# Hybrid block: gated short convolution, state-space mixer and gated feed-forward network

A Trainium2 kernel in raw Bass, and a series of changes to it. Each change is traced through the code, then its result is given.

The kernel runs one block over 256 tokens: an RMS norm, a gated convolution branch and an eight-group state-space branch, a merged output projection with residual, and a gated feed-forward network. SP streams weight pieces through four slots. For each piece the scalar engine's `hi` makes a float32r high part, the vector engine's `lo` makes the remainder, and PE multiplies, counted by `weights_hi`, `weights_split` and `weights_used`. Each engine's `stream` hangs extra work on piece numbers: on the scalar and vector engines a step follows that piece's split, and on PE it comes before that piece's product. The eight PSUM banks are shared by projections, transposes and state-space products, and explicit semaphore counts alone order the engines.

## The inputs

The reference program's inputs, by name, type and shape:

~~~text
x: float32 [1, 256, 2048]
norm_mix_g: float32 [1, 2048]
w_in: float32 [1, 2048, 20544]
conv_a_w: float32 [1, 3, 2048]
w_out_a: float32 [1, 2048, 2048]
ssm_conv_w: float32 [1, 4, 6144]
ssm_conv_b: float32 [1, 6144]
dt_bias: float32 [1, 64]
a_log: float32 [1, 64]
d_skip: float32 [1, 64]
ssm_norm_g: float32 [1, 4096]
w_out_ssm: float32 [1, 4096, 2048]
w_o: float32 [1, 2048, 2048]
norm_ffn_g: float32 [1, 2048]
w_ffn_gate: float32 [1, 2048, 5632]
w_ffn_up: float32 [1, 2048, 5632]
w_ffn_down: float32 [1, 5632, 2048]
norm_final_g: float32 [2048]
~~~

## The kernel

This version passes the check below. Parts that the changes do not touch are left out, as marked.

~~~python
import concourse.bass as bass
from concourse import mybir
from contextlib import ExitStack
import numpy as np
FP32 = mybir.dt.float32
FP32R = mybir.dt.float32r
ALU = mybir.AluOpType
ACT = mybir.ActivationFunctionType
P = 128
D_MODEL = 2048
SEQ = 256
EPS = 1e-6
D_INNER = 2 * D_MODEL
HEAD_DIM = 64
HEADS = D_INNER // HEAD_DIM
GROUPS = 8
HEADS_G = HEADS // GROUPS
STATE = 128
CONV_DIM = D_INNER + 2 * GROUPS * STATE
CONV_K = 4
CONV_A_K = 3
D_FF = -(-(8 * D_MODEL) // (3 * 256)) * 256
OFF_GATE_A = 0
OFF_GATE_B = D_MODEL
OFF_A = 2 * D_MODEL
OFF_Z = OFF_A + 3 * D_MODEL
OFF_XBC = OFF_Z + D_INNER
OFF_DT = OFF_XBC + CONV_DIM
COLS = 512
TILES = COLS // P
WARM_UP = 32
KP = 2
SLOTS = 4
CHUNKS = SEQ // P
KD = D_MODEL // P
KF = D_FF // P
NP_D = KD // KP
NP_I = 2 * KD // KP
NP_F = KF // KP
BLK_D = D_MODEL // COLS
BLK_F = D_FF // COLS
DVE_COLS = 5 * D_MODEL // 8
CONV_TILES = CONV_DIM // P
PC_CONV_W = 0
PC_CONV_B = PC_CONV_W + CONV_K * CONV_TILES
PC_MIX_G = PC_CONV_B + CONV_TILES
PC_CONV_A = PC_MIX_G + KD
PC_SSM_G = PC_CONV_A + CONV_A_K * KD
PC_FFN_G = PC_SSM_G + 2 * KD
PC_ALL = PC_FFN_G + KD
PC_TABLES = -(-PC_ALL // P)
N_BC = 0
N_G = N_BC + 4 * NP_D
N_OS = N_G + GROUPS * 2 * NP_D
N_A = N_OS + BLK_D * (NP_D + NP_I)
N_OA = N_A + BLK_D * 3 * NP_D
N_O = N_OA + BLK_D * 2 * NP_D
N_F = N_O + BLK_D * NP_D
N_DN = N_F + BLK_F * 2 * NP_D
N_END = N_DN + BLK_D * NP_F
def hybrid_block_kernel(nc, x, norm_mix_g, w_in, conv_a_w, w_out_a, ssm_conv_w, ssm_conv_b, dt_bias,
# ... lines 62 to 64 left out
    with ctx:
        KIB = 1024
        BASE = -(-nc.sbuf_base // 64) * 64
# ... lines 68 to 74 left out
        Q, R, CO, W = 80, 168, 184, 189
# ... lines 76 to 107 left out
        S = Q + 64
# ... lines 109 to 145 left out
        ps = ctx.enter_context(nc.psum_tensor("ps", [P, 8, 512], FP32))
        def sem(name):
            return ctx.enter_context(nc.semaphore(name))
# ... lines 149 to 206 left out
        def _(sp):
# ... lines 208 to 248 left out
            for c in range(CHUNKS):
                sp.dma_start(x_res[:, c, :], x_v[:, c, :]).then_inc(x2_landed, 16)
            sp.dma_start(final_b[:, :], norm_final_g.partition_broadcast(P)).then_inc(final_landed, 16)
            with sp.Fori(1, BLK_D) as i:
                load_block(N_O + i * NP_D, w_o[0], NP_D, i * COLS)
# ... lines 254 to 261 left out
            for c in range(CHUNKS):
                sp.wait_ge(fin_ready[c], 2)
                sp.dma_start(out_v[:, c, :], y_out[:, c, :]).then_inc(out_stored, 16)
            sp.wait_ge(out_stored, 16 * CHUNKS)
        @block.gpsimd
        def _(pool):
            nc.gpsimd.memset(zero[:, :], 0.0).then_inc(zero_set, 1)
            nc.gpsimd.memset(ident[:, :], 0.0).then_inc(masks_set, 1)
            nc.gpsimd.memset(upto[:, :], 1.0).then_inc(masks_set, 1)
            nc.gpsimd.memset(after_f[:, :], 1.0).then_inc(masks_set, 1)
# ... lines 272 to 274 left out
                                    base=0, pattern=[[-1, P]], channel_multiplier=1).then_inc(masks_ready, 1)
            nc.gpsimd.affine_select(out=upto[:, :], in_=upto[:, :], compare_op=ALU.is_ge, fill=0.0,
                                    base=0, pattern=[[1, P]], channel_multiplier=-1).then_inc(masks_ready, 1)
            nc.gpsimd.affine_select(out=after_f[:, :], in_=after_f[:, :], compare_op=ALU.is_gt, fill=0.0,
                                    base=0, pattern=[[-1, P]], channel_multiplier=1).then_inc(masks_ready, 1)
            pool.wait_ge(weights_used, N_A)
            nc.gpsimd.memset(a_pre[:, :, 0:CONV_A_K - 1], 0.0).then_inc(pads_zero, 1)
        @block.scalar
        def _(act):
            def hi(n, c):
                s = c % SLOTS
                act.wait_ge(weights_landed[s], (n - s) * (16 // SLOTS) + 16)
                if not (isinstance(n, int) and n < SLOTS):
                    act.wait_ge(weights_used, n - (SLOTS - 1))
                nc.scalar.activation(w_hi[s][:, :, :], raw[s][:, :, :], ACT.Copy).then_inc(weights_hi, 1)
            def stream(n0, pieces, steps):
                for c in range(pieces):
                    hi(n0 + c, c)
                    for f in steps.get(c, []):
                        f()
            def both(a, b):
                return {k: a.get(k, []) + b.get(k, []) for k in sorted(set(a) | set(b))}
            act.wait_ge(zero_set, 1)
            nc.scalar.activation(root[:, :], zero[:, :], ACT.Sqrt).then_inc(root_ready, 1)
            for c in range(CHUNKS):
                act.wait_ge(x_landed[c], 16)
                nc.scalar.activation(x_nrm[:, c, :], x_tok[:, c, :], ACT.Square, accum_out=row_sum[:, c:c + 1])\
                    .then_inc(nrm_sum, 1)
                act.wait_ge(nrm_ms, c + 1)
                nc.scalar.activation(row_rms[:, c:c + 1], row_ms[:, c:c + 1], ACT.Sqrt).then_inc(nrm_rms, 1)
            def norm_hi(b):
                def f():
                    act.wait_ge(params_ready, 1)
                    act.wait_ge(nrm_t, b + 1)
                    for j in range(2):
                        t = 2 * b + j
                        nc.scalar.activation(normed[:, t, 0, :], ps[:, b, j * SEQ:(j + 1) * SEQ], ACT.Copy,
                                             scale=params[:, PC_MIX_G + t:PC_MIX_G + t + 1]).then_inc(nrm_hi, 1)
                return f
            def dt_weights():
                act.wait_ge(dtw_landed, 16)
                nc.scalar.activation(dtw_hi[:, :, :], dtw_raw[:, :, :], ACT.Copy).then_inc(dtw_hi_ok, 1)
                act.wait_ge(heads_landed, 48)
                nc.scalar.activation(anow_b[:, :], alog_b[:, :], ACT.Exp).then_inc(heads_exp, 1)
            def keep_dt_half():
                act.wait_ge(dt_sums, 1)
                nc.scalar.activation(dt_half[:, :], ps[0:HEADS, 7, SEQ:2 * SEQ], ACT.Copy).then_inc(dt_half_kept, 1)
            def dt_exponential():
                act.wait_ge(dt_step, 3)
                nc.scalar.activation(dt_tmp[3][:, :], dt_tmp[2][:, :], ACT.Exp).then_inc(dt_exp, 1)
            def decays():
                act.wait_ge(cs_ready, 1)
                nc.scalar.activation(dec_end[:, :], ps[:, 7, 0:HEADS], ACT.Exp).then_inc(decays_ready, 1)
                nc.scalar.activation(dec_in[:, :], ps[:, 7, HEADS:2 * HEADS], ACT.Exp).then_inc(decays_ready, 1)
            def copy_block(q, used, bank):
                def f():
                    act.wait_ge(weights_used, used)
                    if not (isinstance(q, int) and q == 0):
                        act.wait_ge(conv_taps, q * 12)
                    else:
                        act.wait_ge(pads_zero, 1)
                    nc.scalar.activation(x_pre[:, :, CONV_K - 1:CONV_K - 1 + SEQ], blk2(bank), ACT.Copy)\
                        .then_inc(acc_copied, 1)
                return f
            def conv_first_tap(q, tile):
                def f():
                    act.wait_ge(acc_copied, q + 1)
                    if not (isinstance(q, int) and q == 0):
                        act.wait_ge(conv_act, q)
                    if not isinstance(q, int):
                        act.wait_ge(x_t, 2 * (q - 4))
                    for m in range(TILES):
                        nc.scalar.activation(
                            x_conv[:, m, :], x_pre[:, m, CONV_K - 1:CONV_K - 1 + SEQ], ACT.Identity,
                            scale=params[:, bass.ds(tile + (PC_CONV_W + (CONV_K - 1) * CONV_TILES + m), 1)],
                            bias=params[:, bass.ds(tile + (PC_CONV_B + m), 1)]).then_inc(conv_first, 1)
                return f
            def conv_silu(q, dst):
                def f():
                    act.wait_ge(conv_taps, (q + 1) * 12)
                    if isinstance(q, int) and q in (2, 3):
                        act.wait_ge(cb_ready, 1)
                    nc.scalar.activation(dst[:, :, :], x_conv[:, :, :], ACT.Silu).then_inc(conv_act, 1)
                return f
            def keep_b(i):
                def f():
                    act.wait_ge(b_t, i + 1)
                    nc.scalar.activation(b_first[:, TILES * i:TILES * (i + 1), :].rearrange("p g n -> p (g n)"),
                                         ps[:, 6, :], ACT.Copy).then_inc(b_kept, 1)
                return f
            def keep_c(i):
                def f():
                    act.wait_ge(conv_act, 2 * i + 2)
                    nc.scalar.activation(c_last[:, TILES * i:TILES * (i + 1), :], c_feat[:, :, P:2 * P],
                                         ACT.Copy).then_inc(c_kept, 1)
                return f
            B_TILE, C_TILE = D_INNER // P, D_INNER // P + GROUPS
            def c_steps(i):
                n = N_BC + (2 * i + 2) * NP_D
                return {1: [keep_b(i), copy_block(2 * i + 1, n, 4)],
                        2: [conv_first_tap(2 * i + 1, C_TILE + TILES * i)],
                        5: [conv_silu(2 * i + 1, c_feat), keep_c(i)]}
            for i in range(2):
                n = N_BC + 2 * i * NP_D
                steps = {9: [copy_block(2 * i, n + NP_D, 0)],
                         10: [conv_first_tap(2 * i, B_TILE + TILES * i)],
                         13: [conv_silu(2 * i, b_feat)]}
                if i == 0:
                    steps |= {c: [norm_hi(0), norm_hi(1)] if c == 0 else [norm_hi(c + 1)] for c in range(7)}
                    steps = both(steps, {6: [dt_weights], 10: [keep_dt_half], 14: [dt_exponential]})
                else:
                    steps = both(steps, both(c_steps(0), {3: [decays]}))
                stream(n, 2 * NP_D, steps)
            def now(g):
                def f():
                    act.wait_ge(c_kept, 2)
                    act.wait_ge(b_kept, 2)
                    if not (isinstance(g, int) and g == 0):
                        act.wait_ge(y_second, g)
                    nc.scalar.activation(b_now[:, :], b_first[:, bass.ds(g, 1), :].rearrange("p a n -> p (a n)"),
                                         ACT.Copy).then_inc(now_kept, 1)
                    nc.scalar.activation(c_now[:, :], c_last[:, bass.ds(g, 1), :].rearrange("p a n -> p (a n)"),
                                         ACT.Copy).then_inc(now_kept, 1)
                return f
            def keep_z(g, used):
                def f():
                    act.wait_ge(weights_used, used)
                    if not (isinstance(g, int) and g == 0):
                        act.wait_ge(g_sq, 2 * g)
                    nc.scalar.activation(z_act[:, :, :], ps[:, 4:6, :], ACT.Silu).then_inc(z_kept, 1)
                return f
            def seg_exponential(g, b):
                def f():
                    act.wait_ge(seg_ready, 4 * g + b + 1)
                    if not (isinstance(g, int) and g == 0):
                        act.wait_ge(y_first if b < 2 else y_second, g)
                    nc.scalar.activation(mix[:, b, :, :].rearrange("p h l -> p (h l)"), ps[:, 2 + b % 2, :],
                                         ACT.Exp).then_inc(seg_exp, 1)
                return f
            def keep_state(g):
                def f():
                    act.wait_ge(y_first, g + 1)
                    if not (isinstance(g, int) and g == 0):
                        act.wait_ge(y_second, g)
                    nc.scalar.activation(state_sb[:, :], ps[:, 6, :], ACT.Copy).then_inc(state_kept, 1)
                return f
            def group_squares(g):
                def f():
                    for c in range(CHUNKS):
                        act.wait_ge(y_sum, 6 * g + 6)
                        nc.scalar.activation(z_act[:, c, :], y[:, c, :], ACT.Square,
                                             accum_out=grp_sum[:, c:c + 1]).then_inc(g_sq, 1)
                return f
            def group_root(g):
                def f():
                    act.wait_ge(g_ms, g + 1)
                    nc.scalar.activation(grp_rms[:, :], grp_ms[:, :], ACT.Sqrt).then_inc(g_rms, 1)
                return f
            def keep_yz_hi(g):
                def f():
                    for m in range(TILES):
                        act.wait_ge(yz_t, 2 * g + m // 2 + 1)
                        nc.scalar.activation(
                            yz[:, bass.ds(TILES * g + m, 1), 0, :].rearrange("p a t -> p (a t)"),
                            ps[:, 6 + m // 2, (m % 2) * SEQ:(m % 2 + 1) * SEQ],
                            ACT.Copy, scale=params[:, bass.ds(TILES * g + (PC_SSM_G + m), 1)]).then_inc(yz_hi, 1)
                return f
            def own_steps(g):
                n = N_G + g * (2 * NP_D)
                return {5: [seg_exponential(g, 0)], 8: [seg_exponential(g, 1)], 11: [seg_exponential(g, 2)],
                        13: [seg_exponential(g, 3)],
                        9: [copy_block(g + 4, n + NP_D, 0)],
                        10: [conv_first_tap(g + 4, g * TILES)],
                        14: [conv_silu(g + 4, x_conv)]}
            def last_steps(g):
                n = N_G + g * (2 * NP_D)
                return {1: [now(g)], 2: [keep_z(g, n + 2 * NP_D)], 5: [keep_state(g)], 9: [group_squares(g)],
                        10: [group_root(g)], 14: [keep_yz_hi(g)]}
            stream(N_G, 2 * NP_D, both(c_steps(1), own_steps(0)))
            with act.Fori(0, GROUPS - 1) as g:
                stream((N_G + 2 * NP_D) + g * (2 * NP_D), 2 * NP_D, both(last_steps(g), own_steps(g + 1)))
            def gate(func, used, n_freed, freed, scale=None):
                def f():
                    act.wait_ge(weights_used, used)
                    if n_freed is not None:
                        act.wait_ge(freed, n_freed)
                    if scale is None:
                        nc.scalar.activation(gate_val[:, :, :], ps[:, 0:2, :], func).then_inc(gate_done, 1)
                        return
                    act.wait_ge(h_rstd, 1)
                    for t in range(CHUNKS):
                        ins = nc.scalar.activation(gate_val[:, t, :], ps[:, t, :], func, scale=scale[:, t:t + 1])
                    ins.then_inc(gate_done, 1)
                return f
            def keep_hi(dst, i, v):
                def f():
                    act.wait_ge(val_t, v + 1)
                    nc.scalar.activation(dst[:, bass.ds(TILES * i, TILES), 0, :], blk2(4), ACT.Copy)\
                        .then_inc(out_hi, 1)
# ... lines 474 to 481 left out
                def f():
                    act.wait_ge(weights_used, N_A + NP_D + i * (3 * NP_D))
                    if not first:
                        act.wait_ge(ch_done, i)
                    nc.scalar.activation(a_c[:, :, :], ps[:, 0:2, :], ACT.Copy).then_inc(ac_kept, 1)
# ... lines 487 to 506 left out
                def f():
                    act.wait_ge(weights_used, N_A + 3 * NP_D + i * (3 * NP_D))
                    act.wait_ge(ch_t, i + 1)
                    nc.scalar.activation(a_tok[:, :, :], ps[:, 4:6, :], ACT.Copy).then_inc(b_tok_kept, 1)
                return f
            def keep_a_hi(i):
                def f():
                    act.wait_ge(a_done, i + 1)
                    nc.scalar.activation(ya[:, bass.ds(TILES * i, TILES), 0, :], a_val[:, :, :], ACT.Copy)\
                        .then_inc(a_hi, 1)
# ... lines 517 to 533 left out
                def f():
                    for t in range(CHUNKS):
                        act.wait_ge(h_sum, 2 * c + t + 1)
                        if not (isinstance(c, int) and c == 0 and t == 0):
                            act.wait_ge(h_sq, 2 * c + t)
                        nc.scalar.activation(junk[:, :], h_tok[:, t, bass.ds(c * COLS, COLS)], ACT.Square,
                                             accum_out=row_part[:, t, bass.ds(c, 1)]).then_inc(h_sq, 1)
                return f
            def keep_h_hi(c):
                def f():
                    for m in range(TILES):
                        act.wait_ge(h_t, 2 * c + m // 2 + 1)
                        nc.scalar.activation(
                            normed[:, bass.ds(TILES * c + m, 1), 0, :].rearrange("p a t -> p (a t)"),
                            ps[:, 6 + m // 2, (m % 2) * SEQ:(m % 2 + 1) * SEQ], ACT.Copy,
                            scale=params[:, bass.ds(TILES * c + (PC_FFN_G + m), 1)]).then_inc(h_hi, 1)
# ... lines 550 to 555 left out
            def h_root():
                act.wait_ge(h_ms, 1)
                nc.scalar.activation(row_rms[:, :], row_ms[:, :], ACT.Sqrt).then_inc(h_rms, 1)
            def f_own(i, first=False):
                n = N_F + i * (2 * NP_D)
# ... lines 561 to 563 left out
            with act.Fori(0, BLK_F - 1) as i:
                stream((N_F + 2 * NP_D) + i * (2 * NP_D), 2 * NP_D,
                       both({5: [keep_hi(ff, i, i + BLK_D)]}, f_own(i + 1)))
            def d_squares(c):
                def f():
                    for t in range(CHUNKS):
                        square_h(c, t)
                return f
            def square_h(c, t):
                act.wait_ge(d_summed, 2 * c + t + 1)
                act.wait_ge(h_sq, 2 * BLK_D)
                if c or t:
                    act.wait_ge(d_sq, 2 * c + t)
                nc.scalar.activation(junk[:, :], h_tok[:, t, c * COLS:(c + 1) * COLS], ACT.Square,
                                     accum_out=row_part[:, t, c:c + 1]).then_inc(d_sq, 1)
            stream(N_DN, 2 * NP_F, {5: [keep_hi(ff, BLK_F - 1, BLK_D + BLK_F - 1)], NP_F + 3: [d_squares(0)]})
            stream(N_DN + 2 * NP_F, 2 * NP_F, {3: [d_squares(1)], NP_F + 3: [d_squares(2)]})
            nc.scalar.activation(root[:, :], zero[:, :], ACT.Sqrt)
            for t in range(CHUNKS):
                square_h(BLK_D - 1, t)
                act.wait_ge(h_ms, t + 2)
                nc.scalar.activation(row_rms[:, t:t + 1], row_ms[:, t:t + 1], ACT.Sqrt).then_inc(h_rms, 1)
                act.wait_ge(h_rstd, t + 2)
                act.wait_ge(d_gained, 2 * (BLK_D - 1) + t + 1)
                nc.scalar.activation(y_out[:, t, DVE_COLS:], y_out[:, t, DVE_COLS:], ACT.Copy, scale=row_rstd[:, t:t + 1])\
                    .then_inc(fin_ready[t], 1)
        @block.vector
        def _(dve):
            def lo(n, c):
                s = c % SLOTS
                dve.wait_ge(weights_hi, n + 1)
                nc.vector.tensor_tensor(w_lo[s][:, :, :], raw[s][:, :, :], w_hi[s][:, :, :].bitcast(FP32),
                                        ALU.subtract).then_inc(weights_split, 1)
            def stream(n0, pieces, steps):
                for c in range(pieces):
                    lo(n0 + c, c)
                    for f in steps.get(c, []):
                        f()
            def both(a, b):
                return {k: a.get(k, []) + b.get(k, []) for k in sorted(set(a) | set(b))}
            dve.wait_ge(masks_ready, 3)
            nc.vector.tensor_copy(after[:, :], after_f[:, :]).then_inc(after_ready, 1)
            for c in range(CHUNKS):
                dve.wait_ge(nrm_sum, c + 1)
                nc.vector.tensor_scalar(row_ms[:, c:c + 1], row_sum[:, c:c + 1], 1.0 / D_MODEL, EPS, ALU.mult, ALU.add)\
                    .then_inc(nrm_ms, 1)
                dve.wait_ge(nrm_rms, c + 1)
                nc.vector.reciprocal(row_rstd[:, c:c + 1], row_rms[:, c:c + 1]).then_inc(nrm_rstd, 1)
                dve.wait_ge(nrm_rstd, c + 1)
                nc.vector.tensor_scalar(x_nrm[:, c, :], x_tok[:, c, :], row_rstd[:, c:c + 1], None, ALU.mult)\
                    .then_inc(nrm_scaled, 1)
            dve.wait_ge(params_t, 1)
            nc.vector.tensor_copy(params[:, :], ps[:, 7, 0:PC_ALL]).then_inc(params_ready, 1)
            dve.wait_ge(params_ready, 1)
            def norm_lo(b):
                def f():
                    dve.wait_ge(nrm_hi, 2 * b + 2)
                    for j in range(2):
                        t = 2 * b + j
                        nc.vector.scalar_tensor_tensor(
                            out=normed[:, t, 1, :], in0=ps[:, b, j * SEQ:(j + 1) * SEQ],
                            scalar=params[:, PC_MIX_G + t:PC_MIX_G + t + 1], in1=normed[:, t, 0, :].bitcast(FP32),
                            op0=ALU.mult, op1=ALU.subtract).then_inc(nrm_lo, 1)
                return f
            def dt_weights():
                dve.wait_ge(dtw_hi_ok, 1)
                nc.vector.tensor_tensor(dtw_lo[:, :, :], dtw_raw[:, :, :], dtw_hi[:, :, :].bitcast(FP32),
                                        ALU.subtract).then_inc(dtw_ready, 1)
            def keep_dt_cols():
                dve.wait_ge(dt_half_kept, 1)
                nc.vector.tensor_tensor(dt_cols[:, :], ps[0:HEADS, 7, 0:SEQ], dt_half[:, :], ALU.add)\
                    .then_inc(dt_cols_kept, 1)
            def dt_link(ins):
                ins.then_inc(dt_step, 1)
# ... lines 638 to 645 left out
            def dt_argument():
                dve.wait_ge(dt_raw, 1)
                dve.wait_ge(heads_landed, 48)
                dt_link(nc.vector.tensor_tensor(by_chunk(v[:, :]), by_chunk(ps[:, 6, 0:CHUNKS * HEADS]),
                                                over_chunks(bias_b[:, :]), ALU.add))
# ... lines 651 to 674 left out
            def conv_tap(q, tile, j):
                def f():
                    before = 12 * q + 4 * (CONV_K - 2 - j)
                    for m in range(TILES):
# ... lines 679 to 682 left out
                        nc.vector.scalar_tensor_tensor(
                            out=x_conv[:, m, :], in0=x_pre[:, m, j:j + SEQ],
                            scalar=params[:, bass.ds(tile + (PC_CONV_W + j * CONV_TILES + m), 1)],
                            in1=x_conv[:, m, :], op0=ALU.mult, op1=ALU.add).then_inc(conv_taps, 1)
                return f
            def keep_cb(i):
                def f():
                    dve.wait_ge(cb_ready, i + 1)
                    for c in range(CHUNKS):
                        nc.vector.tensor_tensor(cb[:, TILES * i:TILES * (i + 1), c, :],
                                                ps[:, 6 + c, :].rearrange("p (g l) -> p g l", l=P),
                                                upto[:, :].unsqueeze(1).to_broadcast([P, TILES, P]), ALU.mult)\
                            .then_inc(cb_kept, 1)
                return f
            B_TILE, C_TILE = D_INNER // P, D_INNER // P + GROUPS
            def conv_steps(q, tile, s):
                return {s: [conv_tap(q, tile, 2)], s + 1: [conv_tap(q, tile, 1)], s + 2: [conv_tap(q, tile, 0)]}
            def c_steps(i):
                return both(conv_steps(2 * i + 1, C_TILE + TILES * i, 2), {11 if i else 9: [keep_cb(i)]})
            for i in range(2):
                steps = conv_steps(2 * i, B_TILE + TILES * i, 10)
                if i == 0:
                    steps = both(steps, {c: [norm_lo(0), norm_lo(1)] if c == 0 else [norm_lo(c + 1)]
                                         for c in range(7)})
                    steps = both(steps, {6: [dt_weights], 10: [keep_dt_cols], 13: [dt_argument], 15: [dt_rest]})
                else:
                    steps = both(steps, c_steps(0))
                stream(N_BC + 2 * i * NP_D, 2 * NP_D, steps)
            def seg_input(g, b):
                c, h = b // 2, HEADS_G * g + 4 * (b % 2)
                def f():
                    if not (isinstance(g, int) and g == 0 and b == 0):
                        dve.wait_ge(seg_ready, 4 * g + b)
# ... lines 716 to 722 left out
                return f
            def seg_mix(g, b):
                def f():
                    dve.wait_ge(seg_exp, 4 * g + b + 1)
                    nc.vector.tensor_tensor(
                        mix[:, b, :, :], mix[:, b, :, :],
                        cb[:, bass.ds(g, 1), b // 2, :].to_broadcast([P, 4, P]), ALU.mult).then_inc(mix_ready, 1)
                return f
# ... lines 731 to 748 left out
            def sum_first(g):
                def f():
                    dve.wait_ge(y_first, g + 1)
                    nc.vector.tensor_tensor(y[:, 0, :], y[:, 0, :], ps[:, 7, :], ALU.add).then_inc(y_sum, 1)
                return f
# ... lines 754 to 768 left out
            def group_mean(g):
                def f():
                    dve.wait_ge(g_sq, 2 * g + 2)
                    nc.vector.tensor_scalar(grp_ms[:, :], grp_sum[:, :], 1.0 / COLS, EPS, ALU.mult, ALU.add)\
                        .then_inc(g_ms, 1)
                return f
            def group_scale(g):
                def f():
                    dve.wait_ge(g_rms, g + 1)
                    nc.vector.reciprocal(grp_rstd[:, :], grp_rms[:, :]).then_inc(g_rstd, 1)
                    dve.wait_ge(g_rstd, g + 1)
                    for c in range(CHUNKS):
                        nc.vector.tensor_scalar(y[:, c, :], y[:, c, :], grp_rstd[:, c:c + 1], None, ALU.mult)\
                            .then_inc(g_scaled, 1)
                return f
            def keep_yz_lo(g):
                def f():
                    for m in range(TILES):
                        dve.wait_ge(yz_hi, 4 * g + 2 * (m // 2) + 2)
                        nc.vector.scalar_tensor_tensor(
                            out=yz[:, bass.ds(TILES * g + m, 1), 1, :].rearrange("p a t -> p (a t)"),
                            in0=ps[:, 6 + m // 2, (m % 2) * SEQ:(m % 2 + 1) * SEQ],
                            scalar=params[:, bass.ds(TILES * g + (PC_SSM_G + m), 1)],
                            in1=yz[:, bass.ds(TILES * g + m, 1), 0, :].rearrange("p a t -> p (a t)").bitcast(FP32),
                            op0=ALU.mult, op1=ALU.subtract).then_inc(yz_lo, 1)
                return f
            def own_steps(g):
                seg = {s: [seg_input(g, b)] for b, s in enumerate((2, 5, 8, 10))}
                mixes = {s: [seg_mix(g, b)] for b, s in enumerate((5, 8, 11, 14))}
                return both(both(mixes, seg), conv_steps(g + 4, g * TILES, 10))
            def last_steps(g):
                return {1: [prepare_x(g)], 5: [sum_first(g)], 8: [sum_second(g)], 9: [group_mean(g)],
                        10: [group_scale(g)], 14: [keep_yz_lo(g)]}
            stream(N_G, 2 * NP_D, both(c_steps(1), own_steps(0)))
            with dve.Fori(0, GROUPS - 1) as g:
                stream((N_G + 2 * NP_D) + g * (2 * NP_D), 2 * NP_D, both(last_steps(g), own_steps(g + 1)))
            def keep_lo(dst, i, v):
                def f():
                    dve.wait_ge(out_hi, v + 1)
                    nc.vector.tensor_tensor(dst[:, bass.ds(TILES * i, TILES), 1, :], blk2(4),
                                            dst[:, bass.ds(TILES * i, TILES), 0, :].bitcast(FP32), ALU.subtract)\
                        .then_inc(out_lo, 1)
                return f
            def keep_merged_b(i):
                def f():
                    dve.wait_ge(weights_used, N_OS + (NP_D + NP_I) + i * (NP_D + NP_I))
                    dve.wait_ge(gate_done, i + 1)
                    nc.vector.tensor_tensor(merged_b[:, :, bass.ds(COLS * i, COLS)], ps[:, 2:4, :],
                                            gate_val[:, :, :], ALU.mult).then_inc(mb_done, 1)
# ... lines 818 to 822 left out
                def f():
                    dve.wait_ge(weights_used, N_A + 2 * NP_D + i * (3 * NP_D))
                    dve.wait_ge(ac_kept, i + 1)
                    if not first:
                        dve.wait_ge(a_b_t, i)
                    nc.vector.tensor_tensor(a_tok[:, :, :], ps[:, 2:4, :], a_c[:, :, :], ALU.mult).then_inc(ch_done, 1)
# ... lines 829 to 842 left out
                def f():
                    dve.wait_ge(a_b_t, i + 1)
                    dve.wait_ge(a_taps, 8 * i + 8)
                    if not first:
                        dve.wait_ge(a_lo, i)
                        dve.wait_ge(a_hi, i)
                    nc.vector.tensor_tensor(a_val[:, :, :], blk2(6), a_conv[:, :, :], ALU.mult).then_inc(a_done, 1)
                return f
            def keep_a_lo(i):
                def f():
                    dve.wait_ge(a_hi, i + 1)
                    nc.vector.tensor_tensor(ya[:, bass.ds(TILES * i, TILES), 1, :], a_val[:, :, :],
                                            ya[:, bass.ds(TILES * i, TILES), 0, :].bitcast(FP32), ALU.subtract)\
                        .then_inc(a_lo, 1)
# ... lines 857 to 884 left out
                def f():
                    dve.wait_ge(weights_used, N_O + NP_D + c * NP_D)
                    dve.wait_ge(x2_landed, 16 * CHUNKS)
                    bank = 2 * (c % 2) if isinstance(c, int) else None
                    for t in range(CHUNKS):
                        nc.vector.tensor_tensor(h_tok[:, t, bass.ds(c * COLS, COLS)], ps[:, bank + t, :],
                                                x_res[:, t, bass.ds(c * COLS, COLS)], ALU.add).then_inc(h_sum, 1)
                return f
            def keep_h_lo(c):
                def f():
                    for m in range(TILES):
                        dve.wait_ge(h_hi, 4 * c + 2 * (m // 2) + 2)
                        nc.vector.scalar_tensor_tensor(
                            out=normed[:, TILES * c + m, 1, :],
                            in0=ps[:, 6 + m // 2, (m % 2) * SEQ:(m % 2 + 1) * SEQ],
                            scalar=params[:, PC_FFN_G + TILES * c + m:PC_FFN_G + TILES * c + m + 1],
                            in1=normed[:, TILES * c + m, 0, :].bitcast(FP32),
                            op0=ALU.mult, op1=ALU.subtract).then_inc(h_lo, 1)
# ... lines 903 to 936 left out
                def f():
                    dve.wait_ge(weights_used, N_DN + (c + 1) * NP_F)
                    for t in range(CHUNKS):
                        add_down(c, t)
# ... lines 941 to 945 left out
                def f():
                    dve.wait_ge(final_landed, 16)
                    for t in range(CHUNKS):
                        apply_gain(c, t)
# ... lines 950 to 968 left out
        def _(pe):
            def features(src, k0, bank, c, k_all):
# ... lines 971 to 985 left out
                return f
            def tokens(src, k0, bank, c, k_all, tiles=range(CHUNKS)):
                def f():
                    s = c % SLOTS
# ... lines 990 to 999 left out
                return f
            def stream(n0, products, steps):
                for c, multiply in enumerate(products):
                    for f in steps.get(c, []):
                        f()
                    pe.wait_ge(weights_split, n0 + c + 1)
                    multiply().then_inc(weights_used, 1)
            def both(a, b):
                return {k: a.get(k, []) + b.get(k, []) for k in sorted(set(a) | set(b))}
            def feature_block(src, bank, pieces, c0=0):
                return [features(src, c0 * KP, bank, c0 + c, pieces * KP) for c in range(pieces)]
            def token_block(src, bank, pieces, c0=0):
                return [(lambda c=c: tokens(src, c * KP, bank, c0 + c, pieces * KP)()) for c in range(pieces)]
            def wait(s, v):
                return lambda: pe.wait_ge(s, v)
            pe.wait_ge(masks_ready, 3)
            for _ in range(WARM_UP):
                nc.tensor.transpose(ps[:, 7, 0:P], ident[:, :], ident[:, :])
            for c in range(CHUNKS):
                pe.wait_ge(nrm_scaled, c + 1)
                for b in range(KD // 2 if c else KD // 2 - 1):
                    if b == KD // 2 - 1:
                        pe.wait_ge(params_ready, 1)
                    for j in range(2):
                        for cc in ([c] if b < 7 else range(CHUNKS)):
                            t = 2 * b + j
                            last = nc.tensor.transpose(ps[:, b, j * SEQ + cc * P:j * SEQ + (cc + 1) * P],
                                                       x_nrm[:, cc, t * P:(t + 1) * P], ident[:, :])
                    if c == CHUNKS - 1:
                        last.then_inc(nrm_t, 1)
                if c == 0:
                    pe.wait_ge(rows_landed, 16 * len(parameter_loads))
                    for j in range(PC_TABLES):
                        n = min(P, PC_ALL - j * P)
                        last = nc.tensor.transpose(ps[:, 7, j * P:j * P + n], par_rows[0:n, j, :], ident[0:n, 0:n])
                    last.then_inc(params_t, 1)
            def project_dt():
                pe.wait_ge(dtw_ready, 1)
# ... lines 1038 to 1043 left out
            def transpose_dt():
# ... lines 1045 to 1048 left out
                last.then_inc(dt_raw, 1)
            def running_sums():
                pe.wait_ge(dt_step, 20)
                nc.tensor.matmul(ps[:, 7, 0:HEADS], after_f[:, :], loga[:, 0, :], start=True, stop=True)
                nc.tensor.matmul(ps[:, 7, HEADS:2 * HEADS], upto[:, :], loga[:, 1, :], start=True, stop=True)\
                    .then_inc(cs_ready, 1)
            def transpose_b(i):
                def f():
                    pe.wait_ge(conv_act, 2 * i + 1)
                    pe.wait_ge(*((cb_kept, 2) if i else (dt_step, 1)))
                    for m in range(TILES):
                        last = nc.tensor.transpose(ps[:, 6, m * P:(m + 1) * P], b_feat[:, m, 0:P], ident[:, :])
                    last.then_inc(b_t, 1)
                return f
            def multiply_cb(i):
                def f():
                    pe.wait_ge(conv_act, 2 * i + 2)
                    pe.wait_ge(b_kept, i + 1)
                    pe.wait_ge(decays_ready, 2)
                    for c in range(CHUNKS):
                        for m in range(TILES):
                            last = nc.tensor.matmul(ps[:, 6 + c, m * P:(m + 1) * P], b_feat[:, m, c * P:(c + 1) * P],
                                                    c_feat[:, m, c * P:(c + 1) * P], start=True, stop=True)
                    last.then_inc(cb_ready, 1)
                return f
            for i in range(2):
                steps = {15: [transpose_b(i)]}
                if i == 0:
                    steps |= {c: [wait(nrm_lo, max(4, 2 * c + 2))] for c in range(8)}
                    steps |= {8: [project_dt], 11: [transpose_dt]}
                else:
                    steps |= {0: [wait(acc_copied, 1)], 1: [running_sums], 7: [multiply_cb(0)], 8: [wait(acc_copied, 2)]}
                stream(N_BC + 2 * i * NP_D,
                       feature_block(normed, 0, NP_D) + feature_block(normed, 4, NP_D, NP_D), steps)
            def segment(g, b):
                def f():
                    pe.wait_ge(seg_in, 8 * g + 2 * b + 2)
                    if not (isinstance(g, int) and g == 0 and b < 2):
                        pe.wait_ge(seg_exp, 4 * g + b - 1)
                    else:
                        pe.wait_ge(after_ready, 1)
# ... lines 1090 to 1113 left out
                def f():
                    pe.wait_ge(xprep, 5 * g + 5)
                    pe.wait_ge(now_kept, 2 * g + 2)
                    pe.wait_ge(mix_ready, 4 * g + 2)
                    nc.tensor.matmul(ps[:, 6, :], b_now[:, :], xdec[:, :], start=True, stop=True)
                    own_products(0).then_inc(y_first, 1)
                return f
            def second_chunk(g):
                def f():
                    pe.wait_ge(state_kept, g + 1)
                    pe.wait_ge(y_sum, 6 * g + 1)
                    pe.wait_ge(mix_ready, 4 * g + 4)
                    nc.tensor.matmul(ps[:, 6, :], c_now[:, :], state_sb[:, :], start=True, stop=True)
                    own_products(1).then_inc(y_second, 1)
                return f
            def transpose_yz(g):
                def f():
                    pe.wait_ge(g_scaled, 2 * g + 2)
                    for b in range(2):
                        for j in range(2):
                            for c in range(CHUNKS):
                                m = 2 * b + j
                                last = nc.tensor.transpose(ps[:, 6 + b, j * SEQ + c * P:j * SEQ + (c + 1) * P],
                                                           y[:, c, m * P:(m + 1) * P], ident[:, :])
                        last.then_inc(yz_t, 1)
                return f
            def own_steps(g):
                steps = {s: [segment(g, b)] for b, s in enumerate((3, 6, 9, 11))}
                return both(steps, {0: [wait(acc_copied, 3 if isinstance(g, int) else g + 4)],
                                    15: [transpose_x(g)]})
            def last_steps(g):
                return {3: [first_chunk(g)], 6: [second_chunk(g)], 12: [transpose_yz(g)]}
            group_products = feature_block(normed, 0, NP_D) + token_block(normed, 4, NP_D, NP_D)
            stream(N_G, group_products, both(own_steps(0), {8: [wait(acc_copied, 4)], 10: [multiply_cb(1)]}))
            with pe.Fori(0, GROUPS - 1) as g:
                stream((N_G + 2 * NP_D) + g * (2 * NP_D), group_products,
                       both(both(last_steps(g), own_steps(g + 1)), {8: [wait(z_kept, g + 1)]}))
            def transpose_value(v, src, bank, ready, first, freed, done, steps_free=1):
                def f():
                    pe.wait_ge(ready, v + 1)
                    if not first:
                        pe.wait_ge(freed, steps_free * v)
                    for m in range(TILES):
# ... lines 1157 to 1163 left out
            stream(N_OS, os_products,
                   both(last_steps(GROUPS - 1),
                        {0: [wait(acc_copied, 4 + GROUPS)],
                         8: [wait(seg_exp, 4 * GROUPS)],
                         NP_D + NP_I - KP: [wait(yz_lo, 4 * GROUPS)]}))
            with pe.Fori(0, BLK_D - 1) as i:
                stream((N_OS + NP_D + NP_I) + i * (NP_D + NP_I), os_products,
                       {0: [wait(gate_done, i + 1)], 8: [wait(mb_done, i + 1)]})
            def transpose_ch(i, first=False):
                def f():
                    if not first:
                        pe.wait_ge(a_done, i)
                    transpose_value(i, a_tok, 6, ch_done, True, None, ch_t)()
                return f
            def transpose_b_part(i):
                def f():
                    pe.wait_ge(a_pre_kept, i + 1)
                    transpose_value(i, a_tok, 6, b_tok_kept, True, None, a_b_t)()
# ... lines 1182 to 1241 left out
_INS = ["x", "norm_mix_g", "w_in", "conv_a_w", "w_out_a", "ssm_conv_w", "ssm_conv_b", "dt_bias", "a_log", "d_skip",
        "ssm_norm_g", "w_out_ssm", "w_o", "norm_ffn_g", "w_ffn_gate", "w_ffn_up", "w_ffn_down", "norm_final_g"]
_OUTS = [((1, SEQ, D_MODEL), "float32")]
def kernel(**inputs):
# ... lines 1246 to 1251 left out
    for name in _INS:
        a = _np.ascontiguousarray(inputs[name])
        arrays[f"in_{name}_dram"] = a
        args.append(nc.dram_tensor(f"in_{name}_dram", a.shape, _mybir.dt.from_np(a.dtype), kind="ExternalInput").ap())
    for i, (shape, dtype) in enumerate(_OUTS):
        dt = _mybir.dt.from_np(_np.dtype(dtype))
        args.append(nc.dram_tensor(f"out_{i}_dram", shape, dt, kind="ExternalOutput").ap())
# ... lines 1259 to 1262 left out
~~~

## The check

Each version is built for the chip and then run in the instruction-level simulator with its race detector on. The run must end, and the outputs must be finite and agree with the reference within bounds. A version can fail by a data race (a PSUM bank conflict among them), a semaphore race, a deadlock, NaN or inf, wrong values, a read of memory that it has not written, or a refusal by the build. The simulator fills memory that was never written with NaN and refuses most reads of bytes that still belong to an earlier tile.

## Change 1, to the kernel above

~~~diff
--- before.py
+++ after.py
@@ -28,7 +28,6 @@
 OFF_DT = OFF_XBC + CONV_DIM
 COLS = 512
 TILES = COLS // P
-WARM_UP = 32
 KP = 2
 SLOTS = 4
 CHUNKS = SEQ // P
@@ -442,10 +441,10 @@
             def own_steps(g):
                 n = N_G + g * (2 * NP_D)
                 return {5: [seg_exponential(g, 0)], 8: [seg_exponential(g, 1)], 11: [seg_exponential(g, 2)],
-                        13: [seg_exponential(g, 3)],
+                        14: [seg_exponential(g, 3)],
                         9: [copy_block(g + 4, n + NP_D, 0)],
                         10: [conv_first_tap(g + 4, g * TILES)],
-                        14: [conv_silu(g + 4, x_conv)]}
+                        13: [conv_silu(g + 4, x_conv)]}
             def last_steps(g):
                 n = N_G + g * (2 * NP_D)
                 return {1: [now(g)], 2: [keep_z(g, n + 2 * NP_D)], 5: [keep_state(g)], 9: [group_squares(g)],
@@ -612,8 +611,9 @@
                 dve.wait_ge(nrm_rstd, c + 1)
                 nc.vector.tensor_scalar(x_nrm[:, c, :], x_tok[:, c, :], row_rstd[:, c:c + 1], None, ALU.mult)\
                     .then_inc(nrm_scaled, 1)
-            dve.wait_ge(params_t, 1)
-            nc.vector.tensor_copy(params[:, :], ps[:, 7, 0:PC_ALL]).then_inc(params_ready, 1)
+                if c == 0:
+                    dve.wait_ge(params_t, 1)
+                    nc.vector.tensor_copy(params[:, :], ps[:, 7, 0:PC_ALL]).then_inc(params_ready, 1)
             dve.wait_ge(params_ready, 1)
             def norm_lo(b):
                 def f():
@@ -698,7 +698,7 @@
             def conv_steps(q, tile, s):
                 return {s: [conv_tap(q, tile, 2)], s + 1: [conv_tap(q, tile, 1)], s + 2: [conv_tap(q, tile, 0)]}
             def c_steps(i):
-                return both(conv_steps(2 * i + 1, C_TILE + TILES * i, 2), {11 if i else 9: [keep_cb(i)]})
+                return both(conv_steps(2 * i + 1, C_TILE + TILES * i, 2), {9: [keep_cb(i)]})
             for i in range(2):
                 steps = conv_steps(2 * i, B_TILE + TILES * i, 10)
                 if i == 0:
@@ -793,8 +793,8 @@
                             op0=ALU.mult, op1=ALU.subtract).then_inc(yz_lo, 1)
                 return f
             def own_steps(g):
-                seg = {s: [seg_input(g, b)] for b, s in enumerate((2, 5, 8, 10))}
-                mixes = {s: [seg_mix(g, b)] for b, s in enumerate((5, 8, 11, 14))}
+                seg = {2 + 3 * b: [seg_input(g, b)] for b in range(4)}
+                mixes = {5 + 3 * b: [seg_mix(g, b)] for b in range(4)}
                 return both(both(mixes, seg), conv_steps(g + 4, g * TILES, 10))
             def last_steps(g):
                 return {1: [prepare_x(g)], 5: [sum_first(g)], 8: [sum_second(g)], 9: [group_mean(g)],
@@ -1013,13 +1013,11 @@
             def wait(s, v):
                 return lambda: pe.wait_ge(s, v)
             pe.wait_ge(masks_ready, 3)
-            for _ in range(WARM_UP):
-                nc.tensor.transpose(ps[:, 7, 0:P], ident[:, :], ident[:, :])
             for c in range(CHUNKS):
                 pe.wait_ge(nrm_scaled, c + 1)
+                if c == CHUNKS - 1:
+                    pe.wait_ge(params_ready, 1)
                 for b in range(KD // 2 if c else KD // 2 - 1):
-                    if b == KD // 2 - 1:
-                        pe.wait_ge(params_ready, 1)
                     for j in range(2):
                         for cc in ([c] if b < 7 else range(CHUNKS)):
                             t = 2 * b + j
@@ -1074,7 +1072,7 @@
             for i in range(2):
                 steps = {15: [transpose_b(i)]}
                 if i == 0:
-                    steps |= {c: [wait(nrm_lo, max(4, 2 * c + 2))] for c in range(8)}
+                    steps |= {c: [wait(nrm_lo, 2 * c + 2)] for c in range(8)}
                     steps |= {8: [project_dt], 11: [transpose_dt]}
                 else:
                     steps |= {0: [wait(acc_copied, 1)], 1: [running_sums], 7: [multiply_cb(0)], 8: [wait(acc_copied, 2)]}
@@ -1138,13 +1136,12 @@
                         last.then_inc(yz_t, 1)
                 return f
             def own_steps(g):
-                steps = {s: [segment(g, b)] for b, s in enumerate((3, 6, 9, 11))}
-                return both(steps, {0: [wait(acc_copied, 3 if isinstance(g, int) else g + 4)],
-                                    15: [transpose_x(g)]})
+                steps = {3 + 3 * b: [segment(g, b)] for b in range(4)}
+                return both(steps, {0: [wait(acc_copied, g + 4)], 15: [transpose_x(g)]})
             def last_steps(g):
                 return {3: [first_chunk(g)], 6: [second_chunk(g)], 12: [transpose_yz(g)]}
             group_products = feature_block(normed, 0, NP_D) + token_block(normed, 4, NP_D, NP_D)
-            stream(N_G, group_products, both(own_steps(0), {8: [wait(acc_copied, 4)], 10: [multiply_cb(1)]}))
+            stream(N_G, group_products, both(own_steps(0), {7: [multiply_cb(1)], 8: [wait(acc_copied, 4)]}))
             with pe.Fori(0, GROUPS - 1) as g:
                 stream((N_G + 2 * NP_D) + g * (2 * NP_D), group_products,
                        both(both(last_steps(g), own_steps(g + 1)), {8: [wait(z_kept, g + 1)]}))
~~~

The change removes the PE warm-up, moves the `params` copy between the two normalisation passes, respaces the `segment`, `seg_mix`, `conv_silu` and `multiply_cb(1)` steps, and makes the first product wait for `nrm_lo` at 2. Two things are to be checked: whether banks 6 and 7 are free when `multiply_cb(1)` writes them, and whether `norm_lo(1)` has read bank 1 before the first product writes it.

`multiply_cb(1)` writes `ps[:, 6 + c, ...]`, banks 6 and 7, now at step 7 of the `N_G` stream. `keep_cb(0)` read both banks earlier and raised `cb_kept` to 2, which PE awaited in `transpose_b(1)`. That transpose refilled bank 6, `keep_b(1)` read it, and `multiply_cb(1)` waits for `b_kept` at 2. Both banks are free.

A feature block of 512 columns by 256 tokens is 1,024 fp32 per partition, so the first product writes banks 0 and 1. Bank 1 holds the transposes that `norm_hi(1)` and `norm_lo(1)` read. Piece 0 now waits for `nrm_lo` at 2·0 + 2 = 2 and for `weights_split` at 1. `norm_lo(0)` alone brings 2, having waited for `nrm_hi` at 2, which is `norm_hi(0)`. The split rests on `hi(0, 0)`, issued before `norm_hi(0)`.

So no wait puts the two scalar `Copy` reads of `norm_hi(1)` before PE's write of bank 1. The Trainium skill's page "PSUM — Partial Sum Buffer" states that such a pair is not arbitrated: it raises an error and corrupts data.

Verdict: it fails with a data race.

Result: the version failed with a data race.

~~~text
PsumBankConflict: PSUM bank conflict (core 0): PE WRITE(ps) and the earlier Activation READ(ps) both use PSUM bank 1, partitions 0-31, and nothing orders them: the earlier instruction is Activation instruction #10 and engine PE is only synchronized with Activation instructions through #8. Two engines may not access one 2048-byte PSUM bank within the same 32-partition quadrant at the same time, reads included and whether or not their bytes overlap (here partitions 0-127 on Activation and 0-127 on PE): the bank is one single-ported RAM per partition and the hardware does not arbitrate. On trn2 the NEFF runs to completion and NRT reports TRAINIUM_NC_ERROR_TYPE_PSUM_COLLISION (NRT_EXEC_COMPLETED_WITH_ERR, code 1004), a colliding read can return corrupted data and a colliding Activation or DVE write is mostly dropped; measured for every pairing of a PE write, an Activation read or write and a DVE read or write in one block, clean across quadrants and across banks. Order the two with a semaphore wait, or put them on different banks. (neuron-cc's scheduler fences such pairs, in a pass concourse does not run; Tile serializes the accesses to each PSUM bank.)
[cut]
~~~

## Change 2, to the kernel above

~~~diff
--- before.py
+++ after.py
@@ -28,7 +28,6 @@
 OFF_DT = OFF_XBC + CONV_DIM
 COLS = 512
 TILES = COLS // P
-WARM_UP = 32
 KP = 2
 SLOTS = 4
 CHUNKS = SEQ // P
@@ -442,10 +441,10 @@
             def own_steps(g):
                 n = N_G + g * (2 * NP_D)
                 return {5: [seg_exponential(g, 0)], 8: [seg_exponential(g, 1)], 11: [seg_exponential(g, 2)],
-                        13: [seg_exponential(g, 3)],
+                        14: [seg_exponential(g, 3)],
                         9: [copy_block(g + 4, n + NP_D, 0)],
                         10: [conv_first_tap(g + 4, g * TILES)],
-                        14: [conv_silu(g + 4, x_conv)]}
+                        13: [conv_silu(g + 4, x_conv)]}
             def last_steps(g):
                 n = N_G + g * (2 * NP_D)
                 return {1: [now(g)], 2: [keep_z(g, n + 2 * NP_D)], 5: [keep_state(g)], 9: [group_squares(g)],
@@ -612,8 +611,9 @@
                 dve.wait_ge(nrm_rstd, c + 1)
                 nc.vector.tensor_scalar(x_nrm[:, c, :], x_tok[:, c, :], row_rstd[:, c:c + 1], None, ALU.mult)\
                     .then_inc(nrm_scaled, 1)
-            dve.wait_ge(params_t, 1)
-            nc.vector.tensor_copy(params[:, :], ps[:, 7, 0:PC_ALL]).then_inc(params_ready, 1)
+                if c == 0:
+                    dve.wait_ge(params_t, 1)
+                    nc.vector.tensor_copy(params[:, :], ps[:, 7, 0:PC_ALL]).then_inc(params_ready, 1)
             dve.wait_ge(params_ready, 1)
             def norm_lo(b):
                 def f():
@@ -698,7 +698,7 @@
             def conv_steps(q, tile, s):
                 return {s: [conv_tap(q, tile, 2)], s + 1: [conv_tap(q, tile, 1)], s + 2: [conv_tap(q, tile, 0)]}
             def c_steps(i):
-                return both(conv_steps(2 * i + 1, C_TILE + TILES * i, 2), {11 if i else 9: [keep_cb(i)]})
+                return both(conv_steps(2 * i + 1, C_TILE + TILES * i, 2), {9: [keep_cb(i)]})
             for i in range(2):
                 steps = conv_steps(2 * i, B_TILE + TILES * i, 10)
                 if i == 0:
@@ -793,8 +793,8 @@
                             op0=ALU.mult, op1=ALU.subtract).then_inc(yz_lo, 1)
                 return f
             def own_steps(g):
-                seg = {s: [seg_input(g, b)] for b, s in enumerate((2, 5, 8, 10))}
-                mixes = {s: [seg_mix(g, b)] for b, s in enumerate((5, 8, 11, 14))}
+                seg = {2 + 3 * b: [seg_input(g, b)] for b in range(4)}
+                mixes = {5 + 3 * b: [seg_mix(g, b)] for b in range(4)}
                 return both(both(mixes, seg), conv_steps(g + 4, g * TILES, 10))
             def last_steps(g):
                 return {1: [prepare_x(g)], 5: [sum_first(g)], 8: [sum_second(g)], 9: [group_mean(g)],
@@ -1013,13 +1013,11 @@
             def wait(s, v):
                 return lambda: pe.wait_ge(s, v)
             pe.wait_ge(masks_ready, 3)
-            for _ in range(WARM_UP):
-                nc.tensor.transpose(ps[:, 7, 0:P], ident[:, :], ident[:, :])
             for c in range(CHUNKS):
                 pe.wait_ge(nrm_scaled, c + 1)
+                if c == CHUNKS - 1:
+                    pe.wait_ge(params_ready, 1)
                 for b in range(KD // 2 if c else KD // 2 - 1):
-                    if b == KD // 2 - 1:
-                        pe.wait_ge(params_ready, 1)
                     for j in range(2):
                         for cc in ([c] if b < 7 else range(CHUNKS)):
                             t = 2 * b + j
@@ -1138,13 +1136,12 @@
                         last.then_inc(yz_t, 1)
                 return f
             def own_steps(g):
-                steps = {s: [segment(g, b)] for b, s in enumerate((3, 6, 9, 11))}
-                return both(steps, {0: [wait(acc_copied, 3 if isinstance(g, int) else g + 4)],
-                                    15: [transpose_x(g)]})
+                steps = {3 + 3 * b: [segment(g, b)] for b in range(4)}
+                return both(steps, {0: [wait(acc_copied, g + 4)], 15: [transpose_x(g)]})
             def last_steps(g):
                 return {3: [first_chunk(g)], 6: [second_chunk(g)], 12: [transpose_yz(g)]}
             group_products = feature_block(normed, 0, NP_D) + token_block(normed, 4, NP_D, NP_D)
-            stream(N_G, group_products, both(own_steps(0), {8: [wait(acc_copied, 4)], 10: [multiply_cb(1)]}))
+            stream(N_G, group_products, both(own_steps(0), {7: [multiply_cb(1)], 8: [wait(acc_copied, 4)]}))
             with pe.Fori(0, GROUPS - 1) as g:
                 stream((N_G + 2 * NP_D) + g * (2 * NP_D), group_products,
                        both(both(last_steps(g), own_steps(g + 1)), {8: [wait(z_kept, g + 1)]}))
~~~

The change removes the PE warm-up, copies `params` between the two normalisation passes, and respaces the `segment`, `seg_mix`, `conv_silu`, `keep_cb(1)` and `multiply_cb(1)` steps. Two things are to be checked: whether `params` is copied out of bank 7 before PE writes that bank again, and whether each wait in the respaced group steps is met by work that does not itself stand behind that wait.

In pass c = 0 PE writes its chunk's columns of banks 0 to 6, then writes the parameter transposes to bank 7: 128 + 128 + 96 = 352 columns, all of `PC_ALL`, so nothing rests on the warm-up. The vector engine raises `nrm_scaled` to 1 before it waits for `params_t`, so PE can reach those transposes. In pass c = 1 PE waits for `params_ready` at 1 before any write, and bank 7 is written at b = 7. The copy comes first.

`segment` at PE steps 3, 6, 9, 12 takes `seg_input` from vector steps 2, 5, 8, 11. `seg_exponential` at scalar steps 5, 8, 11, 14 follows it, and `seg_mix` stands at the same vector steps behind `lo`, with PE already past. `conv_silu` at 13 follows the taps of 10 to 12. `keep_cb(1)` at 9 takes PE step 7, whose `conv_act` of 4 needs scalar step 5 and vector steps 2 to 4. PE's step 0 wait for `acc_copied` at 4 is met by `copy_block(3, ...)` at scalar step 1, which needs `weights_used` at 32 and `conv_taps` at 36 and stands behind `keep_b(1)`, which needs `b_t` at 2, all from the stream before.

Verdict: it passes the check.

Result: the version passed the check.

## Change 3, on top of change 2

~~~diff
--- before.py
+++ after.py
@@ -280,6 +280,10 @@
             nc.gpsimd.memset(a_pre[:, :, 0:CONV_A_K - 1], 0.0).then_inc(pads_zero, 1)
         @block.scalar
         def _(act):
+            for dst, src in parameter_loads:
+                act.dma_start(dst, src).then_inc(rows_landed, 16)
+            for dst, src in ((bias_b, dt_bias), (alog_b, a_log), (skip_b, d_skip)):
+                act.dma_start(dst[:, :], src[0].partition_broadcast(P)).then_inc(heads_landed, 16)
             def hi(n, c):
                 s = c % SLOTS
                 act.wait_ge(weights_landed[s], (n - s) * (16 // SLOTS) + 16)
@@ -299,11 +303,12 @@
                 act.wait_ge(x_landed[c], 16)
                 nc.scalar.activation(x_nrm[:, c, :], x_tok[:, c, :], ACT.Square, accum_out=row_sum[:, c:c + 1])\
                     .then_inc(nrm_sum, 1)
+            for c in range(CHUNKS):
                 act.wait_ge(nrm_ms, c + 1)
                 nc.scalar.activation(row_rms[:, c:c + 1], row_ms[:, c:c + 1], ACT.Sqrt).then_inc(nrm_rms, 1)
+            act.wait_ge(params_ready, 1)
             def norm_hi(b):
                 def f():
-                    act.wait_ge(params_ready, 1)
                     act.wait_ge(nrm_t, b + 1)
                     for j in range(2):
                         t = 2 * b + j
~~~

The change issues the `parameter_loads` and head-vector DMAs at the start of the scalar block, splits the Square and Sqrt loops, and waits for `params_ready` once before `norm_hi`. Two things are to be checked: whether the awaited counts of `rows_landed` and `heads_landed` cover every DMA that writes the buffers then read, and whether the split loops can pass `nrm_ms` and `params_ready` without a cycle.

In the version it starts from, PE gets past `pe.wait_ge(rows_landed, 16 * len(parameter_loads))` and the scalar engine past `act.wait_ge(heads_landed, 48)`, so those loads are already issued there, and by no line of the scalar block. The diff adds a second set and removes none. `rows_landed` now totals 32 per entry and `heads_landed` 96, against unchanged waits for half.

The added loads open the scalar block with no wait before them, and their targets include `par_rows`, which the existing loads also write. The Trainium skill's page "DMA: Bandwidth & Descriptors" states that only a waited completion count orders two DMAs. Here two writes of the same `par_rows` bytes are unordered. Nor is PE's wait sound: increments from both sets can make up its count while some row has landed from neither.

The split loops are harmless. Both Squares need only `x_landed`; the vector engine's c = 0 turn needs `nrm_rms` at 1, then `params_t`, and the scalar engine has issued both Sqrts before it waits for `params_ready`. The double write of `par_rows` is a race.

Verdict: it fails with a data race.

Result: the version failed with a data race.

~~~text
RaceCondition: Single-core race (core 0)
WRITE(par_rows_80) without proper synchronization with prior op WRITE(par_rows_80) that updates rows_landed to 16, but this WRITE only waited on rows_landed >= 0. Both are SDMA packets (numbered per (queue, engine) ring, over the whole run, in the order their producers registered them): prior is packets on HWDGE queue of Activation (qActDynamicHW) engines 0,1,2,3,4,5,6,7,8,9,10,11,12,13,14,15 (#0 on engine 0); current is packets on HWDGE queue of SP (qSPDynamicHW) engines 0,1,2,3,4,5,6,7,8,9,10,11,12,13,14,15 (#2 on engine 0): different DMA queues, and nothing but a waited semaphore orders pac [cut]
[cut]
~~~

## Change 4, to the kernel above

~~~diff
--- before.py
+++ after.py
@@ -371,9 +371,9 @@
             B_TILE, C_TILE = D_INNER // P, D_INNER // P + GROUPS
             def c_steps(i):
                 n = N_BC + (2 * i + 2) * NP_D
-                return {1: [keep_b(i), copy_block(2 * i + 1, n, 4)],
-                        2: [conv_first_tap(2 * i + 1, C_TILE + TILES * i)],
-                        5: [conv_silu(2 * i + 1, c_feat), keep_c(i)]}
+                return {1: [keep_b(i)], 2: [copy_block(2 * i + 1, n, 4)],
+                        3: [conv_first_tap(2 * i + 1, C_TILE + TILES * i)],
+                        7: [conv_silu(2 * i + 1, c_feat), keep_c(i)]}
             for i in range(2):
                 n = N_BC + 2 * i * NP_D
                 steps = {9: [copy_block(2 * i, n + NP_D, 0)],
@@ -1077,7 +1077,7 @@
                     steps |= {c: [wait(nrm_lo, max(4, 2 * c + 2))] for c in range(8)}
                     steps |= {8: [project_dt], 11: [transpose_dt]}
                 else:
-                    steps |= {0: [wait(acc_copied, 1)], 1: [running_sums], 7: [multiply_cb(0)], 8: [wait(acc_copied, 2)]}
+                    steps |= {0: [wait(acc_copied, 1)], 1: [running_sums], 9: [multiply_cb(0)], 8: [wait(acc_copied, 2)]}
                 stream(N_BC + 2 * i * NP_D,
                        feature_block(normed, 0, NP_D) + feature_block(normed, 4, NP_D, NP_D), steps)
             def segment(g, b):
~~~

The change moves the scalar engine's `copy_block`, `conv_first_tap`, `conv_silu` and `keep_c` in `c_steps` to later pieces, and PE's `multiply_cb(0)` from step 7 to 9. Two things are to be checked: whether `conv_tap` at vector step 2 can receive `conv_first` from scalar step 3 without a cycle, and whether `keep_cb(0)` at vector step 9 can receive `cb_ready` from PE step 9.

`NP_D` is 8, so `c_steps(0)` runs in the stream that starts at piece 16. Scalar step 3 begins with `hi(19, 3)`, which waits for `weights_used` at 16, and slot 3 last held piece 15. `copy_block(1, 16, 4)` at step 2 needs `weights_used` at 16 and `conv_taps` at 12. All of this belongs to the stream before. `conv_first_tap` stands ahead of `decays` in the list and waits on the scalar engine's own counts. The scalar engine therefore issues the first taps while the vector engine stands at step 2. `c_steps(1)` repeats this from piece 32, with `weights_used` at 32.

PE's `stream` calls a step before it waits for that piece's split, so step 9 needs `weights_split` at 25, from vector step 8. `multiply_cb(0)` waits for `b_kept` at 1 from scalar step 1, `decays_ready` at 2 from step 3, and `conv_act` at 2 from step 7. The last needs `conv_taps` at 24 from vector steps 2 to 4, and `hi(23, 7)` needs `weights_used` at 20. None of these stands behind vector step 9, so `keep_cb(0)` receives `cb_ready`.

Verdict: it passes the check.

Result: the version passed the check.

## Change 5, on top of change 4

~~~diff
--- before.py
+++ after.py
@@ -698,7 +698,7 @@
             def conv_steps(q, tile, s):
                 return {s: [conv_tap(q, tile, 2)], s + 1: [conv_tap(q, tile, 1)], s + 2: [conv_tap(q, tile, 0)]}
             def c_steps(i):
-                return both(conv_steps(2 * i + 1, C_TILE + TILES * i, 2), {11 if i else 9: [keep_cb(i)]})
+                return both(conv_steps(2 * i + 1, C_TILE + TILES * i, 3), {13 if i else 11: [keep_cb(i)]})
             for i in range(2):
                 steps = conv_steps(2 * i, B_TILE + TILES * i, 10)
                 if i == 0:
@@ -1077,7 +1077,7 @@
                     steps |= {c: [wait(nrm_lo, max(4, 2 * c + 2))] for c in range(8)}
                     steps |= {8: [project_dt], 11: [transpose_dt]}
                 else:
-                    steps |= {0: [wait(acc_copied, 1)], 1: [running_sums], 9: [multiply_cb(0)], 8: [wait(acc_copied, 2)]}
+                    steps |= {0: [wait(acc_copied, 1)], 1: [running_sums], 7: [multiply_cb(0)], 8: [wait(acc_copied, 2)]}
                 stream(N_BC + 2 * i * NP_D,
                        feature_block(normed, 0, NP_D) + feature_block(normed, 4, NP_D, NP_D), steps)
             def segment(g, b):
~~~

The change moves the vector engine's taps in `c_steps` one piece later and `keep_cb` two pieces later, and returns PE's `multiply_cb(0)` to step 7. Two things are to be checked: whether `multiply_cb(0)` can receive `conv_act` from `conv_silu` at scalar step 7 without a cycle, and whether `keep_cb` has read banks 6 and 7 before PE writes them again.

In the stream that starts at piece 16, PE reaches step 7 after product 22, which needs `weights_split` at 23 from vector step 6. `multiply_cb(0)` waits there for `conv_act` at 2. `conv_silu(1, c_feat)` stands at scalar step 7 behind `hi(23, 7)`, which needs `weights_used` at 20, and PE has already counted 23. It also needs `conv_taps` at 24, from the taps at vector steps 3, 4 and 5, and those take `conv_first_tap` from scalar step 3. `b_kept` and `decays_ready` come from scalar steps 1 and 3. The vector engine waits for `cb_ready` only at step 11, so no circle closes.

`multiply_cb(0)` fills banks 6 and 7. PE's next write to bank 6 is `transpose_b(1)` at step 15, which waits for `cb_kept` at 2, one increment from each chunk of `keep_cb(0)`. Bank 7 is written later still, by `multiply_cb(1)`. That one fills both banks at step 10 of the next stream, and `keep_cb(1)` reads them at vector step 13. PE's product 14 waits for `weights_split` at 47 from `lo(46, 14)`, queued behind `keep_cb(1)`, before PE goes on to step 15.

Verdict: it passes the check.

Result: the version passed the check.

## Change 6, to the kernel above

~~~diff
--- before.py
+++ after.py
@@ -698,12 +698,11 @@
             def conv_steps(q, tile, s):
                 return {s: [conv_tap(q, tile, 2)], s + 1: [conv_tap(q, tile, 1)], s + 2: [conv_tap(q, tile, 0)]}
             def c_steps(i):
-                return both(conv_steps(2 * i + 1, C_TILE + TILES * i, 2), {11 if i else 9: [keep_cb(i)]})
+                return both(conv_steps(2 * i + 1, C_TILE + TILES * i, 2), {9: [keep_cb(i)]})
             for i in range(2):
                 steps = conv_steps(2 * i, B_TILE + TILES * i, 10)
                 if i == 0:
-                    steps = both(steps, {c: [norm_lo(0), norm_lo(1)] if c == 0 else [norm_lo(c + 1)]
-                                         for c in range(7)})
+                    steps = both(steps, {c: [norm_lo(c + 2)] for c in range(6)})
                     steps = both(steps, {6: [dt_weights], 10: [keep_dt_cols], 13: [dt_argument], 15: [dt_rest]})
                 else:
                     steps = both(steps, c_steps(0))
@@ -793,8 +792,8 @@
                             op0=ALU.mult, op1=ALU.subtract).then_inc(yz_lo, 1)
                 return f
             def own_steps(g):
-                seg = {s: [seg_input(g, b)] for b, s in enumerate((2, 5, 8, 10))}
-                mixes = {s: [seg_mix(g, b)] for b, s in enumerate((5, 8, 11, 14))}
+                seg = {2 + 3 * b: [seg_input(g, b)] for b in range(4)}
+                mixes = {5 + 3 * b: [seg_mix(g, b)] for b in range(4)}
                 return both(both(mixes, seg), conv_steps(g + 4, g * TILES, 10))
             def last_steps(g):
                 return {1: [prepare_x(g)], 5: [sum_first(g)], 8: [sum_second(g)], 9: [group_mean(g)],
~~~

The change has the first vector stream call `norm_lo(c + 2)` at pieces 0 to 5, puts `keep_cb` at step 9 for both halves, and spaces `seg_input` and `seg_mix` three pieces apart. Two things are to be checked: whether `keep_cb(1)` at step 9 can receive `cb_ready` from PE step 10, and whether the `norm_lo` calls write every low tile of `normed` and bring `nrm_lo` to PE's counts.

`multiply_cb(1)` stays at PE step 10 of the `N_G` stream, which starts at piece 32. PE gets there after product 41, which waits for `weights_split` at 42. `lo(41, 9)` supplies it at the start of vector step 9, ahead of `keep_cb(1)`. `segment(0, 2)` at PE step 9 takes `seg_input(0, 2)` from vector step 8, and `conv_act` at 4 comes from scalar step 5. So `cb_ready` reaches 2 without anything behind `keep_cb(1)`.

In the first stream the calls are `norm_lo(2)` to `norm_lo(7)`. Each writes tiles 2b and 2b + 1, so low tiles 4 to 15 of `normed` are written. No line now calls `norm_lo(0)` or `norm_lo(1)`, and low tiles 0 to 3 are unwritten when the products begin. PE's first wait of that stream is `nrm_lo` at `max(4, 2)` = 4, which `norm_lo(2)` and `norm_lo(3)` satisfy at vector pieces 0 and 1. Product 0 then takes tiles 0 and 1, `KP` = 2 per piece, and reads `normed` bytes that nothing wrote.

A second fault lies later: six calls stop `nrm_lo` at 12, while PE waits for 14 at piece 6. Product 0 comes before it.

Verdict: it reads memory that it has not written, or goes out of bounds.

Result: the version read memory that it had not written, or went out of bounds.

~~~text
RuntimeError: Attempt to read data for sbuf tensor normed_61 (id: 18) accessed memory that's uninitialized
~~~
